# A change to a kernel

A Trainium2 kernel in raw Bass. Each change is traced through the code before it is run; then its result is given, and at the end why.

## The inputs

From the reference program:

~~~python
D_MODEL = 1024
BATCH = 1
SEQ = 256
DEPTH = 1
MEM_LEN = 256
RMS_EPS = 1e-6
SB_HEADS = 16
SB_HEAD_DIM = 64
SB_WIDTH = SB_HEADS * SB_HEAD_DIM
SB_BLOCK = 128
SSM_EXPAND = 2
SSM_INNER = SSM_EXPAND * D_MODEL
SSM_HEAD_DIM = 64
SSM_HEADS = SSM_INNER // SSM_HEAD_DIM
SSM_GROUPS = 4
SSM_STATE = 128
SSM_CONV = 4
SSM_CHUNK = 128
SSM_CONV_DIM = SSM_INNER + 2 * SSM_GROUPS * SSM_STATE
XA_HEADS = 4
XA_HEAD_DIM = D_MODEL // XA_HEADS
FFN_HIDDEN = ((8 * D_MODEL + 767) // 768) * 256
IN_SIZES = (SB_WIDTH, SB_WIDTH, SB_WIDTH, SSM_INNER, SSM_CONV_DIM, SSM_HEADS, D_MODEL, D_MODEL)
IN_WIDTH = 3 * SB_WIDTH + SSM_INNER + SSM_CONV_DIM + SSM_HEADS + 2 * D_MODEL
DEPTH_2 = 2
N_MIXERS = 3
HEAD_DIM = 64
N_MIX_HEADS = 12
MIX_WIDTH = N_MIX_HEADS * HEAD_DIM
N_MEM_HEADS = 4
MEM_WIDTH = N_MEM_HEADS * HEAD_DIM
OUT_WIDTH = MIX_WIDTH + MEM_WIDTH
Q_BLOCK = 128
MLA_Q_RANK = 256
MLA_KV_RANK = 128
MLA_NOPE_DIM = 64
MLA_ROPE_DIM = 32
MLA_V_DIM = 64
ROPE_THETA = 10000.0
def setup_inputs(seed=0):
    out = dict(first_inputs(seed))
    for name, value in second_inputs(seed + 1).items():
        if name != "x":
            out[name + "_2"] = value
    return out
def setup_inputs(seed=0):
    import zlib
    import numpy as np
    out = dict(_drawn_inputs(seed))
    spreads = {}
    factors = {'conv_b': 5.692,
     'g_ssm_norm': 3.977,
     'g_post_mix': 3.158,
     'g_pre_xa': 4.147,
     'g_mem': 2.731,
     'g_post_xa': 3.94,
     'g_pre_ffn': 3.745,
     'g_post_ffn': 5.345,
     'norm_mix_2': 3.481,
     'mem_norm_2': 8.0,
     'mem_q_gain_2': 8.0,
     'mem_k_gain_2': 8.0,
     'fox_q_gain_2': 8.0,
     'fox_k_gain_2': 8.0,
     'mla_qa_norm_2': 8.0,
     'mla_kva_norm_2': 5.242,
     'mla_q_gain_2': 8.0,
     'mla_k_gain_2': 8.0,
     'ffn_conv_b_2': 8.0}
    for name, (base, spread) in spreads.items():
        noise = np.random.default_rng([zlib.crc32(name.encode()), seed]).standard_normal(out[name].shape)
        drawn = base * np.exp(spread * noise) if base else spread * noise
        out[name] = jnp.asarray(drawn.astype(out[name].dtype))
    for name, factor in factors.items():
        out[name] = (out[name] * factor).astype(out[name].dtype)
    return out
~~~

## The kernel

This version passes the check below. Parts that the changes do not touch are left out, as marked.

~~~python
from contextlib import ExitStack
import math
import concourse.bass as bass
from concourse import mybir
F32 = mybir.dt.float32
F32R = mybir.dt.float32r
I32 = mybir.dt.int32
ALU = mybir.AluOpType
ACT = mybir.ActivationFunctionType
AX = mybir.AxisListType.X
P = 128
SEQ = 256
MT = SEQ // P
# ... lines 14 to 18 left out
NEG = -1.0e30
SB_HEADS, SB_DIM = 16, 64
STICK = SB_HEADS // 2
SSM_INNER, SSM_HEADS, SSM_HD, SSM_GROUPS, SSM_STATE = 2048, 32, 64, 4, 128
XBC = SSM_INNER + 2 * SSM_GROUPS * SSM_STATE
GH = SSM_HEADS // SSM_GROUPS
# ... lines 25 to 36 left out
MEM_W = MEM_HEADS * HD
# ... lines 38 to 42 left out
Q_RANK, KV_RANK, ROPE = 256, 128, 32
QK = HD + ROPE
# ... lines 45 to 70 left out
    def at(self, *key):
        assert key not in self.counts, (self.name, key)
        self.n += 1
        self.counts[key] = self.n * self.unit
        return self.sem, self.unit
    def by(self, *key):
        return self.sem, self.unit if self.known is None else self.known[key]
class Kernel:
# ... lines 79 to 84 left out
    def memory(self):
        nc = self.nc
        self.top = -(-nc.sbuf_base // 64) * 64
# ... lines 88 to 90 left out
        self.X_both = self.sb("x", [P, 2, KD, SEQ], F32R)
        self.X = [self.X_both[:, part, :, :] for part in range(2)]
        x_lo_at = self.top - 4 * KD * SEQ
        y_hi_at = self.top
# ... lines 95 to 102 stand in the diff
        self.diag_at = self.top
        self.diag = self.sb("diag", [P, 2, MT, P])
        self.squares = self.sb("squares", [P, 16])
        self.parts = self.sb("norm_parts", [P, 20])
        self.head_cols = self.sb("head_cols", [P, 16])
        self.bcast = self.sb("bcast", [P, 4, 32])
# ... lines 109 to 111 left out
        self.memory_kv_at = self.top
        self.memory_kv = self.sb("memory_kv", [P, MT, 2 * MEM_W])
        self.memory_rstd = self.sb("memory_rstd", [P, MT, MEM_HEADS])
        self.psum_a, self.psum_b, self.psum_c = (
            self.ctx.enter_context(nc.psum_tensor(n, [P, w], F32)) for n, w in (("psum_a", 1024), ("psum_b", 1024), ("psum_c", 2048)))
        self.stage = self.put("stage", [P, 5, P], y_hi_at)
# ... lines 118 to 124 stand in the diff
        self.b_n = self.put("b_n", [P, 2, P], y_hi_at + 14336)
        self.normed_rows = self.put("normed_rows", [P, MT, D], y_hi_at + half)
        self.junk_rows = self.put("junk_rows", [P, MT, D], y_lo_at + half)
        at = self.top = -(-self.top // 128) * 128
# ... lines 129 to 135 left out
        self.dts = self.put("dts", [P, 5, MT, SSM_HEADS], at + 32768)
        self.conv = self.put("conv", [P, 2, 4, SEQ], at + 34048)
        self.cb = self.put("cb", [P, 2, MT, P], self.diag_at)
        self.late = self.put("late", [P, 2, GW], self.memory_kv_at)
# ... lines 140 to 166 left out
        self.cum_rows = self.put("fox_cum_rows", [P, SEQ], at + 37440, F32R)
# ... lines 168 to 187 left out
        self.lat_rope_t = self.put("mla_rope_t", [P, 2, 2, SEQ], at + 31232)
        self.q_raw = self.put("mla_queries_raw", [P, MT, 4 * ROPE], at + 35328)
        self.lat_prob = self.put("mla_prob", [P, 2, 2, 512], x_hi_at)
        self.lat_prob_t = self.put("mla_prob_t", [P, 2, 512], x_lo_at)
# ... lines 192 to 198 stand in the diff
        return tensor
    def put(self, name, shape, offset, dt=F32):
        return self.nc.alloc_sbuf_tensor_at(name, shape, dt, offset=offset)
    def weights(self):
# ... lines 203 to 284 left out
        self.before = {name: UNITS[j - 2] for j, (name, _) in enumerate(UNITS) if j >= 2}
        del self.before["fmq"], self.before["fvf"]
        self.col_of, at = {}, 0
# ... lines 288 to 292 left out
    def semaphores(self, known):
        def new(name, unit=1):
            s = Signal(self.nc, self.ctx, name, known, unit)
            self.signals.append(s)
            return s
# ... lines 298 to 301 left out
        self.rounded, self.split, self.used = new("rounded"), new("split"), new("used")
        self.arrived_first = new("arrived_first", 16)
        self.rounded_part, self.split_part = new("rounded_part"), new("split_part")
        self.masks, self.cols_turned, self.cols_in, self.scaled_gains = (new(n) for n in ("masks", "cols_turned", "cols_in", "scaled_gains"))
        self.out_act, self.out_dve = new("out_act"), new("out_dve")
        (self.norm_sq_act, self.norm_sq_dve, self.norm_mean, self.norm_root, self.scaled_act, self.scaled_dve, self.turned, self.hi_made,
         self.lo_made) = (new(n) for n in ("norm_sq_act", "norm_sq_dve", "norm_mean", "norm_root", "norm_scaled_act", "norm_scaled_dve", "turned",
                                           "hi_made", "lo_made"))
        self.part_made, self.norm_part, self.post_part = new("part_made"), new("norm_part"), new("post_part")
        self.res_added, self.post_sq_act, self.post_gain_dve, self.post_sums, self.post_mean, self.post_root = (
            new(n) for n in ("res_added", "post_sq_act", "post_gain_dve", "post_sums", "post_mean", "post_root"))
        (self.stick_z, self.stick_min, self.stick_exp, self.stick_ln, self.stick_max, self.stick_logs, self.stick_s, self.stick_wt,
         self.stick_wm, self.stick_o, self.stick_hi, self.stick_lo) = (new("stick_" + n) for n in (
             "z", "min", "exp", "ln", "max", "logs", "s", "wt", "wm", "o", "hi", "lo"))
        self.dt_act, self.dt_dve, self.conv_act, self.conv_dve, self.conv_silu, self.xs_turned, self.xs_act, self.xs_dve = (
# ... lines 317 to 326 stand in the diff
        self.gate_made = new("gate_made")
        self.merge_made, self.merge_hi, self.merge_lo = (new("merge_" + n) for n in ("made", "hi", "lo"))
        self.rot_step, self.rot_made = new("rot_step"), new("rot_made")
        self.qk_in_v, self.rope_step_pool = new("sm_qk_in_v"), new("hd_rope_pool")
        (self.qk_turned, self.qk_in, self.scored, self.masked, self.peaked, self.peak_in, self.exped, self.inverse, self.normed,
         self.p_turned, self.p_in, self.weighed, self.o_hi, self.o_lo) = (new("sm_" + n) for n in (
# ... lines 333 to 360 left out
def sync_program(k):
# ... lines 362 to 364 left out
    for p, (key, parts) in enumerate(k.pieces):
# ... lines 366 to 368 left out
        if p == 0:
            _, nk, n, src = parts[0]
            dst = k.raw[:, s, 0:nk * n].rearrange("p (k n) -> p k n", n=n)
            sp.dma_start(dst[:, 0:2, :], src[:, 0:2, :]).then_inc(*k.arrived_first.at())
            sp.dma_start(dst[:, 2:4, :], src[:, 2:4, :]).then_inc(*k.arrived[s].at(*key, 0))
            continue
        for off, nk, n, src in parts:
            dst = k.raw[:, s, 0:nk * n].rearrange("p (k n) -> p k n", n=n)[:, :, off:off + src.shape[2]]
            sp.dma_start(dst, src).then_inc(*k.arrived[s].at(*key, off))
# ... lines 378 to 387 left out
def dve_split(k, n=2):
    dve = k.nc.vector
    for p in range(k.dve_split_at, min(k.dve_split_at + n, len(k.pieces))):
# ... lines 391 to 393 left out
        dve.tensor_tensor(k.w_lo[:, s, 0:size], k.raw[:, s, 0:size], k.w_hi[:, s, 0:size].bitcast(F32),
                          ALU.subtract).then_inc(*k.split.at(*key))
# ... lines 396 to 400 left out
    at = slice(n * j // of, n * (j + 1) // of)
# ... lines 402 to 411 left out
def act_split_quarter(k, h):
    act, first = k.nc.scalar, k.act_split_at == 0
    key, s, at = quarter_of(k, k.act_split_at, h)
# ... lines 415 to 420 left out
def dve_split_quarter(k, h, in_one=False):
    dve = k.nc.vector
    key, s, at = quarter_of(k, k.dve_split_at, h)
    dve.wait_ge(*(k.rounded.by(*key) if in_one else k.rounded_part.by(*key, h)))
    dve.tensor_tensor(k.w_lo[:, s, at], k.raw[:, s, at], k.w_hi[:, s, at].bitcast(F32), ALU.subtract).then_inc(
# ... lines 426 to 437 left out
    before, engines = k.before.get(unit, ("", ""))
# ... lines 439 to 458 left out
    for half, j in enumerate(pieces):
# ... lines 460 to 471 left out
def pe_natural_half(k, ps, key, act_in, n, half, after=None):
# ... lines 473 to 484 left out
    for half in range(2):
        pe_natural_half(k, k.bank[unit], (unit, half), act_in, n, half, after)
def act_copy_out(k, unit, dst, scale=1.0):
# ... lines 488 to 490 left out
def dve_copy_out(k, unit, dst, scale=1.0):
# ... lines 492 to 494 left out
def act_norm(k, tag, src, which=0):
    at = 8 + 4 * which
    k.nc.scalar.activation(k.junk_rows[:, 0, :], src[:, 0, :], ACT.Square, accum_out=k.squares[:, at:at + 1]).then_inc(*k.norm_sq_act.at(tag))
def dve_norm_sums(k, tag, src, which=0):
    dve, at = k.nc.vector, 8 + 4 * which
# ... lines 500 to 506 left out
    pool, at = k.nc.gpsimd, 8 + 4 * which
    pool.wait_ge(*k.norm_mean.by(tag))
    pool.tensor_tensor(k.squares[:, at + 2:at + 4], k.squares[:, at:at + 2], k.half_neg[:, 0:2], ALU.pow).then_inc(*k.norm_root.at(tag))
def dve_norm_scale(k, tag, src, which=0):
    dve, at = k.nc.vector, 8 + 4 * which
    dve.wait_ge(*k.norm_root.by(tag))
    dve.tensor_scalar(k.normed_rows[:, 1, :], src[:, 1, :], k.squares[:, at + 3:at + 4], None, ALU.mult).then_inc(*k.scaled_dve.at(tag))
def act_norm_scale(k, tag, src, which=0):
    act, at = k.nc.scalar, 8 + 4 * which
# ... lines 516 to 531 left out
def pe_turn_by(k, tag, src, diagonal, kd):
    pe = k.nc.tensor
    for j in range(kd):
        ps = quarter(k, j)
        for m in range(MT):
            mm = pe.matmul(ps[:, m * P:(m + 1) * P], src[:, m, j * P:(j + 1) * P], diagonal[:, m, :], start=m == 0, stop=True,
                           skip_group_check=True)
        mm.then_inc(*k.turned.at(tag, j))
def act_turn(k, tag, dst, gain, kd=KD, k_to=0, quarters=False, split_after=None):
    act = k.nc.scalar
    for j in range(kd):
        act.wait_ge(*k.turned.by(tag, j))
        act.activation(dst[0][:, k_to + j, :], quarter(k, j), ACT.Copy,
                       scale=k.cols[:, gain + j:gain + j + 1]).then_inc(*k.hi_made.at(tag, j))
# ... lines 546 to 581 left out
def dve_first_norm(k):
    dve, x = k.nc.vector, k.parts
    def squares(m):
        rows = k.res[:, m, part(1)]
# ... lines 586 to 632 left out
        mm = pe.transpose(quarter(k, j)[:, m * P:(m + 1) * P], k.normed_rows[:, m, j * P:(j + 1) * P], k.ident[:])
# ... lines 634 to 657 left out
def dve_post_parts(k, tag, og, gain):
    dve, x = k.nc.vector, k.parts
    def rows(m, c):
# ... lines 661 to 695 left out
def dve_cross_post(k, halves):
    dve, x = k.nc.vector, k.parts
    def rows(m, c):
# ... lines 699 to 790 left out
        for at in range(0, P, ROPE):
# ... lines 792 to 815 left out
        mm = pe.transpose(ps[:, j * P:j * P + n], k.stage[0:n, j, :], k.ident[0:n, 0:n])
    mm.then_inc(*k.cols_turned.at(tag))
def dve_columns(k, tag, parts, ps):
    dve = k.nc.vector
    first, last = parts[0][0] * P, parts[-1][0] * P + parts[-1][1]
# ... lines 821 to 835 left out
        mm = pe.matmul(z[:, b, SEQ:384], k.k_t[r, j, P:SEQ], k.q_t[r, j, P:SEQ], start=False, stop=False, skip_group_check=True)
# ... lines 837 to 844 left out
        mm = pe.matmul(z[:, b, SEQ:384], k.neg_from[:], L[:, SEQ:384], start=False, stop=True, skip_group_check=True)
# ... lines 846 to 872 left out
def dve_stick_softplus(k, j):
    dve, z, L = k.nc.vector, stick_z(k, j), k.stick_l[:, j % 2, :, :]
    strict = k.strict[:].unsqueeze(1).unsqueeze(1).to_broadcast([P, 2, 2, P])
# ... lines 876 to 881 left out
def dve_stick_weights(k, j):
    dve = k.nc.vector
    strict = k.strict[:].unsqueeze(1).to_broadcast([P, 2, P])
# ... lines 885 to 973 left out
        for half in range(2):
# ... lines 975 to 1013 left out
def pe_dt(k):
    pe, ps = k.nc.tensor, k.bank["dt"]
    for half in range(2):
        pe.wait_ge(*k.split.by("dt", half))
        hi, lo = piece_of(k, ("dt", half), 4, SSM_HEADS)
# ... lines 1019 to 1024 left out
def pe_dt_turn(k):
    pe = k.nc.tensor
    pe.wait_ge(*k.dt_dve.by("rows"))
    for m in range(MT):
        mm = pe.transpose(dt_turn_bank(k)[:, SSM_HEADS * m:SSM_HEADS * (m + 1)], dt_rows(k)[:, m * P:(m + 1) * P],
                          k.ident[0:SSM_HEADS, 0:SSM_HEADS])
    mm.then_inc(*k.dt_turned.at())
def act_dt(k):
    act = k.nc.scalar
    tmp, a = k.dts[:, 2, :, :], k.bcast[:, 1, :]
    act.preload_act_table_set("natural_log_exp_and_others")
    act.activation(a, a, ACT.Exp).then_inc(*k.dt_act.at("a"))
    act.wait_ge(*k.dt_dve.by("min"))
    act.activation(tmp, tmp, ACT.Exp).then_inc(*k.dt_act.at("exp"))
    act.wait_ge(*k.dt_act.by("exp"))
    act.activation(tmp, tmp, ACT.Ln, bias=1.0).then_inc(*k.dt_act.at("ln"))
def dve_dt_sums(k):
    dve, ps = k.nc.vector, k.bank["dt"]
    dve.wait_ge(*k.used.by("dt", 1))
    dve.tensor_reduce(dt_rows(k), ps[0:SSM_HEADS, 0:512].rearrange("p (n t) -> p t n", n=2), AX, ALU.add).then_inc(*k.dt_dve.at("rows"))
def dve_dt(k):
    dve = k.nc.vector
    dt, adt, tmp = (k.dts[:, j, :, :] for j in range(3))
    dve.wait_ge(*k.dt_turned.by())
    for m in range(MT):
        t = dve.tensor_tensor(dt[:, m, :], dt_turn_bank(k)[:, SSM_HEADS * m:SSM_HEADS * (m + 1)], k.bcast[:, 0, :], ALU.add)
    t.then_inc(*k.out_dve.at("dt"))
    dve.wait_ge(*k.out_dve.by("dt"))
    dve.tensor_scalar(tmp, dt, 30.0, None, ALU.min).then_inc(*k.dt_dve.at("min"))
    dve.wait_ge(*k.dt_act.by("ln"))
    dve.tensor_tensor(dt, dt, tmp, ALU.max).then_inc(*k.dt_dve.at("dt"))
    dve.wait_ge(*k.dt_dve.by("dt"))
# ... lines 1057 to 1062 stand in the diff
def act_conv_first(k, unit, u, tile):
    act, ps = k.nc.scalar, k.bank[unit]
    act.wait_ge(*k.used.by(unit, 1))
    for j in range(4):
        t = act.activation(k.conv[:, u, j, :], ps[:, j * SEQ:(j + 1) * SEQ], ACT.Identity,
                           scale=conv_col(k, "conv_w", 3, tile + j), bias=conv_col(k, "conv_b", 0, tile + j))
# ... lines 1069 to 1072 left out
    for half in range(2):
# ... lines 1074 to 1077 left out
    for half in range(2):
# ... lines 1079 to 1089 left out
def pe_turn_back(k, c):
# ... lines 1091 to 1095 left out
    for j in range(4):
        for m in range(MT):
            at = 1024 * u + 512 * m + j * P
            mm = pe.transpose(k.psum_c[:, at:at + P], k.conv[:, u, j, m * P:(m + 1) * P], k.ident[:])
    mm.then_inc(*k.xs_turned.at(c))
def act_turn_back(k, c):
    act, u = k.nc.scalar, c % 2
    act.wait_ge(*k.xs_turned.by(c))
    act.activation(k.y_n[:, 0, c * GW:(c + 1) * GW], k.psum_c[:, 1024 * u:1024 * u + 512], ACT.Copy).then_inc(*k.xs_act.at(c))
def dve_turn_back(k, c):
# ... lines 1106 to 1122 stand in the diff
    act.activation(k.dts[:, 4, 0, :], k.dts[:, 4, 0, :], ACT.Exp).then_inc(*k.cum_exp.at("to_end"))
    act.activation(k.dts[:, 3, :, :], k.dts[:, 3, :, :], ACT.Exp).then_inc(*k.cum_exp.at("eac"))
def ssd_cb():
    return slice(512, 512 + 2 * P)
def ssd_x(k, g):
    return k.y_n[:, :, g * GW:(g + 1) * GW].rearrange("p c (h d) -> p c h d", d=SSM_HD)
def ssd_products(k):
    pe = k.nc.tensor
    for g in range(SSM_GROUPS):
# ... lines 1132 to 1135 left out
        for half in range(2):
# ... lines 1137 to 1148 left out
    for c in range(2):
        unit = f"gs{c}"
        if c == 0:
            pe.wait_ge(*k.ssd_state_in.by(3))
# ... lines 1153 to 1156 left out
        for half in range(2):
# ... lines 1158 to 1167 left out
def pe_ssd_scores(k, g):
    pe = k.nc.tensor
    if g:
        pe.wait_ge(*k.ssd_late.by(g - 1))
        pe.wait_ge(*k.ssd_state_in.by(g - 1))
# ... lines 1173 to 1175 left out
    cb = k.psum_b[:, ssd_cb()]
    for c in range(MT):
        mm = pe.matmul(cb[:, P * c:P * c + P], k.b_t[:, g, P * c:P * c + P], k.c_t[:, g, P * c:P * c + P], start=c == 0, stop=True,
                       skip_group_check=True)
    mm.then_inc(*k.ssd_cb.at(g))
    pe.transpose(k.psum_b[:, 0:P], k.b_t[:, g, 0:P], k.ident[:]).then_inc(*k.ssd_bt.at(g))
def pe_ssd_state(k, g):
    pe = k.nc.tensor
    pe.wait_ge(*k.ssd_bn.by(g))
    pe.wait_ge(*k.ssd_xd.by(g))
    pe.matmul(k.psum_b[:, 0:GW], k.b_n[:, g % 2, :], k.xd[:, :, :].rearrange("p h d -> p (h d)"), start=True,
              stop=True).then_inc(*k.ssd_state.at(g))
def pe_ssd_off(k, g):
    pe = k.nc.tensor
    pe.wait_ge(*k.ssd_state_in.by(g))
    pe.wait_ge(*k.ssd_cbm.by(g))
    pe.matmul(k.psum_b[:, 512:512 + GW], k.c_t[:, g, P:SEQ], k.state[:, :], start=True, stop=True).then_inc(*k.ssd_off.at(g))
def act_ssd_bn(k, g):
    act = k.nc.scalar
    act.wait_ge(*k.ssd_bt.by(g))
    act.activation(k.b_n[:, g % 2, :], k.psum_b[:, 0:P], ACT.Copy).then_inc(*k.ssd_bn.at(g))
def act_ssd_state(k, g):
    act = k.nc.scalar
    act.wait_ge(*k.ssd_state.by(g))
    if g:
        act.wait_ge(*k.ssd_off.by(g - 1))
    act.activation(k.state[:, :], k.psum_b[:, 0:GW], ACT.Copy).then_inc(*k.ssd_state_in.at(g))
def dve_ssd_inputs(k, g):
    dve, u = k.nc.vector, g % 2
    dt = k.dts[:, 0, :, :]
    heads = slice(g * GH, g * GH + GH)
    if g >= 2:
        dve.wait_ge(*k.ssd_own.by(g - 2, 1, 1))
    dve.tensor_tensor(k.xc[:, u, :, :, :], ssd_x(k, g), dt[:, :, heads].unsqueeze(3).to_broadcast([P, MT, GH, SSM_HD]),
                      ALU.mult).then_inc(*k.ssd_xc.at(g))
def dve_ssd_ends(k, g):
    dve, u = k.nc.vector, g % 2
    to_end, heads = k.dts[:, 4, 0, :], slice(g * GH, g * GH + GH)
    dve.wait_ge(*k.cum_exp.by("to_end"))
    dve.wait_ge(*k.ssd_xc.by(g))
    if g:
        dve.wait_ge(*k.ssd_state.by(g - 1))
    dve.tensor_tensor(k.xd[:, :, :], k.xc[:, u, 0, :, :], to_end[:, heads].unsqueeze(2).to_broadcast([P, GH, SSM_HD]),
                      ALU.mult).then_inc(*k.ssd_xd.at(g))
def dve_ssd_scores(k, g):
    dve, u = k.nc.vector, g % 2
    dve.wait_ge(*k.ssd_cb.by(g))
    dve.tensor_tensor(k.cb[:, u, :, :], k.psum_b[:, ssd_cb()].rearrange("p (c t) -> p c t", c=MT),
                      k.upto[:].unsqueeze(1).to_broadcast([P, MT, P]), ALU.mult).then_inc(*k.ssd_cbm.at(g))
def dve_ssd_skip(k, g):
    heads = slice(g * GH, g * GH + GH)
    skip = k.bcast[:, 2, heads].unsqueeze(1).unsqueeze(3).to_broadcast([P, MT, GH, SSM_HD])
    k.nc.vector.tensor_tensor(ssd_x(k, g), ssd_x(k, g), skip, ALU.mult).then_inc(*k.ssd_skip.at(g))
def dve_ssd_late(k, g):
    dve, u = k.nc.vector, g % 2
    eac = k.dts[:, 3, :, :]
    dve.wait_ge(*k.ssd_off.by(g))
    dve.wait_ge(*k.cum_exp.by("eac"))
    dve.tensor_tensor(k.late[:, u, :].rearrange("p (h d) -> p h d", d=SSM_HD),
                      k.psum_b[:, 512:512 + GW].rearrange("p (h d) -> p h d", d=SSM_HD),
                      eac[:, 1, g * GH:g * GH + GH].unsqueeze(2).to_broadcast([P, GH, SSM_HD]), ALU.mult).then_inc(*k.ssd_late.at(g))
    dve.wait_ge(*k.ssd_late.by(g))
# ... lines 1238 to 1271 stand in the diff
def pe_ssd_own(k, n):
    (g, c, q), pe = ssd_steps()[n], k.nc.tensor
    pe.wait_ge(*k.ssd_decay.by(g, c, q))
    pe.wait_ge(*k.ssd_xc.by(g))
    if g >= 1:
# ... lines 1277 to 1283 stand in the diff
    (g, c, q), dve = ssd_steps()[n], k.nc.vector
    if q:
        x_c = k.y_n[:, c, g * GW:(g + 1) * GW]
        dve.wait_ge(*k.ssd_own.by(g, c, q))
        dve.wait_ge(*k.ssd_kept.by(g))
        dve.tensor_tensor(x_c, k.psum_c[:, 512 * c:512 * c + 512], x_c, ALU.add).then_inc(*k.ssd_y.at(g, c))
# ... lines 1290 to 1354 left out
def dve_ssd(k):
# ... lines 1356 to 1375 left out
    for n in range(16):
# ... lines 1377 to 1395 left out
        if g and s == 2:
            dve_z_norm(k, g - 1)
        if n in (3, 4, 7, 8, 12, 15):
# ... lines 1399 to 1411 stand in the diff
    act.wait_ge(*k.used.by(unit, 1))
    if g >= 2:
        act.wait_ge(*k.z_sq.by(g - 2, 1))
    for m in range(MT):
        act.activation(k.gated[:, u, m, :], k.bank[unit][:, 512 * m:512 * m + 512], ACT.Tanh, scale=0.5).then_inc(*k.z_tanh.at(g, m))
# ... lines 1417 to 1447 left out
def pool_z(k, g):
    pool, u = k.nc.gpsimd, g % 2
    pool.wait_ge(*k.z_mean.by(g))
    pool.tensor_tensor(k.small[:, 8 * u + 2:8 * u + 4], k.small[:, 8 * u:8 * u + 2], k.half_neg[:, 0:2], ALU.pow).then_inc(*k.z_root.at(g))
# ... lines 1452 to 1462 left out
    at = k.col_of["g_ssm_norm"] + g * 4 + j
    return [y[:, g * 4 + j, :] for y in k.Y], k.psum_c[:, 1024 * (g % 2) + j * SEQ:1024 * (g % 2) + (j + 1) * SEQ], k.cols[:, at:at + 1]
def act_z_turn(k, g):
    act = k.nc.scalar
    act.wait_ge(*k.z_turned.by(g))
    for j in range(4):
        (hi, _), src, gain = z_part(k, g, j)
        act.activation(hi, src, ACT.Copy, scale=gain).then_inc(*k.z_hi.at(g, j))
def dve_z_turn(k, g):
    dve = k.nc.vector
    for bank in range(2):
        dve.wait_ge(*k.z_hi.by(g, 2 * bank + 1))
        for j in (2 * bank, 2 * bank + 1):
            (hi, lo), src, gain = z_part(k, g, j)
            dve.scalar_tensor_tensor(out=lo, in0=src, scalar=gain, in1=hi.bitcast(F32), op0=ALU.mult,
                                     op1=ALU.subtract).then_inc(*k.z_lo.at(g, j))
# ... lines 1479 to 1491 left out
def dve_ssm_merge(k, c):
# ... lines 1493 to 1495 left out
    for j in range(2):
# ... lines 1497 to 1503 left out
        dve.tensor_tensor(k.X[1][:, tiles, :], g, k.X[0][:, tiles, :].bitcast(F32), ALU.subtract).then_inc(*k.merge_lo.at(c, j))
# ... lines 1505 to 1510 left out
def dve_rotary(k):
# ... lines 1512 to 1523 left out
    for dst, turn in ((k.rotary[:, 1, :, :], 0.0), (k.rotary[:, 0, :, :], 0.25)):
# ... lines 1525 to 1527 left out
        src = ang
        for part in two_pi:
# ... lines 1530 to 1532 left out
            src = red
# ... lines 1534 to 1546 left out
def dve_peaks(k, i, b, peak, causal):
    dve, sc = k.nc.vector, score_of(k, b)
    dve.wait_ge(*k.scored.by(i, b))
    if causal:
        d = sc[:, 0:384].rearrange("p (b t) -> p b t", t=P)[:, 0:3:2, :]
        dve.tensor_tensor(d, d, k.causal[:].unsqueeze(1).to_broadcast([P, 2, P]), ALU.add).then_inc(*k.masked.at(i, b))
        dve.wait_ge(*k.masked.by(i, b))
    for m, (lo, hi) in enumerate(row_parts(causal)):
# ... lines 1555 to 1561 left out
    for m, (lo, hi) in enumerate(row_parts(causal)):
        act.activation(prob[:, b, lo:hi], sc[:, lo:hi], ACT.Exp, bias=peak[:, b, m:m + 1],
                       accum_out=total[:, b, m:m + 1]).then_inc(*k.exped.at(i, b, m))
def dve_normalize(k, i, b, prob, total, causal):
# ... lines 1566 to 1569 left out
    for m, (lo, hi) in enumerate(row_parts(causal)):
        dve.tensor_scalar(prob[:, b, lo:hi], prob[:, b, lo:hi], total[:, b, m:m + 1], None, ALU.mult).then_inc(*k.normed.at(i, b, m))
# ... lines 1572 to 1574 left out
    for j, at in enumerate([0, P, SEQ] if causal else [0, SEQ, P, SEQ + P]):
        mm = pe.transpose(ps[:, j * P:(j + 1) * P], prob[:, b, at:at + P], k.ident[:])
# ... lines 1577 to 1679 left out
        (hi, _), o = cross_out(k, i, b)
# ... lines 1681 to 1698 left out
        (hi, lo), o = cross_out(k, i, b)
# ... lines 1700 to 1703 left out
def pe_gate_up_first(k, ps, w, after):
    pe = k.nc.tensor
    pe.wait_ge(*k.hi_made.by(after, 0))
    for j in range(2):
        hi, lo = (x[:, 0, j * P:(j + 1) * P] for x in w)
# ... lines 1709 to 1711 left out
    for j in range(2):
        pe.matmul(ps[:, 512 * j + SEQ:512 * j + 512], w[0][:, 0, j * P:(j + 1) * P], k.X[1][:, 0, :], start=False, stop=False,
                  skip_group_check=True)
    pe_turn_late(k, after, 0)
def pe_gate_up(k, tag, h, after=None):
# ... lines 1717 to 1723 left out
    for kt in range(1 if after else 0, KD):
        if after:
            pe.wait_ge(*k.lo_made.by(after, kt))
        hi, lo = ([x[:, kt, j * P:(j + 1) * P] for j in range(2)] for x in w)
# ... lines 1728 to 1756 left out
        mm = three(k, k.psum_c[:, D * m + 512 * n:D * m + 512 * n + 512], [x[:, u, m * P:(m + 1) * P] for x in k.hid],
                   [x[:, 512 * n:512 * n + 512] for x in w], False, True)
# ... lines 1759 to 1763 left out
    ps, at = ((b, 0), (b, 512), (c, 0), (c, D), (c, 512), (c, D + 512))[j % 6]
# ... lines 1765 to 1831 left out
    at = k.col_of[name] + (layer * 6 + tap * 2 + j if name == "ffn_conv_w_2" else layer * 2 + j) * FT + h
# ... lines 1833 to 1950 left out
        mm = three(k, (k.psum_a, k.psum_b)[c][:, 512 * m:512 * m + 512], [y[:, kt, m * P:(m + 1) * P] for y in k.Y],
                   [x[:, kt, :] for x in piece_of(k, key, 4, 512)], False, True)
# ... lines 1953 to 1964 left out
    for at in (0, 32, 64, 96):
# ... lines 1966 to 2019 left out
    _, n, at = fox_rows(k, unit)
# ... lines 2021 to 2029 left out
    dst, n, at = fox_rows(k, unit)
# ... lines 2031 to 2046 left out
def act_fox_gate(k):
    act, tmp = k.nc.scalar, k.gate[:, 1, :, :]
# ... lines 2049 to 2051 left out
    act.activation(tmp, tmp, ACT.Ln, bias=1.0).then_inc(*k.fox_gate_act.at("ln"))
def dve_fox_gate(k):
    dve = k.nc.vector
    logf, tmp = (k.gate[:, j, :, :] for j in range(2))
# ... lines 2056 to 2063 left out
def dve_fox_logs(k):
    dve = k.nc.vector
    logf, tmp = (k.gate[:, j, :, :] for j in range(2))
# ... lines 2067 to 2082 left out
    for at in (0, 64):
# ... lines 2084 to 2088 left out
    for at in (32, 96):
# ... lines 2090 to 2092 left out
class FoxPair:
    def __init__(self, k, n):
# ... lines 2095 to 2097 left out
        self.before = ("fox", n - 1)
# ... lines 2099 to 2104 left out
        else:
# ... lines 2106 to 2109 left out
            src, at = (k.fv, P * i) if i < 4 else (k.ft, P * (i - 4))
# ... lines 2111 to 2127 left out
    for j, rows in enumerate((x.q, x.kk)[:1 if x.memory else 2]):
# ... lines 2129 to 2142 left out
def pe_fox_scores(k, n):
# ... lines 2144 to 2148 left out
    for m, (lo, hi) in enumerate(x.parts):
        for b in range(2):
            r = slice(64 * b, 64 * b + 64)
            mm = pe.matmul(x.score[b][:, lo:hi], x.queries[r, P * m:P * m + P], x.keys[r, 0:hi - lo], start=m == 0, stop=x.memory,
                           skip_group_check=True)
# ... lines 2154 to 2157 left out
    for lo, hi in x.parts:
# ... lines 2159 to 2162 left out
    for b in range(2):
        pe.matmul(diagonal_of(x.score[b]), k.ident_r[:], k.causal_r[:].unsqueeze(1).to_broadcast([P, 2, P]), start=False, stop=True,
                  skip_group_check=True).then_inc(*k.scored.at(x.key, b))
# ... lines 2166 to 2169 left out
        for m, (lo, hi) in enumerate(x.parts):
# ... lines 2171 to 2177 left out
        for m, (lo, hi) in enumerate(x.parts):
# ... lines 2179 to 2187 left out
        for m, (lo, hi) in enumerate(x.parts):
# ... lines 2189 to 2193 left out
        for j, at in enumerate([0, SEQ, P, SEQ + P] if x.memory else [0, P, SEQ]):
# ... lines 2195 to 2238 left out
        for half in range(2):
# ... lines 2240 to 2244 left out
def natural_tiles(k, ps, key, act_in, n, k0, nk, first, count, rounds=False, after=None, part_of=None, quarters=False, by_rows=False):
# ... lines 2246 to 2500 left out
    for j, (at, n) in enumerate(((0, Q_RANK), (Q_RANK, KV_RANK))):
# ... lines 2502 to 2505 left out
    at = Q_RANK + KV_RANK
# ... lines 2507 to 2525 left out
    for j, (at, n) in enumerate(((0, Q_RANK), (Q_RANK, KV_RANK))):
# ... lines 2527 to 2531 left out
    for j, (at, n) in enumerate(((0, Q_RANK), (Q_RANK, KV_RANK))):
# ... lines 2533 to 2554 left out
def rotate(k, engine, step, key, x, heads):
    x1, x2 = x[:, :, :, 0:16], x[:, :, :, 16:32]
    c, s = (k.rotary[:, j, :, :].unsqueeze(2).to_broadcast([P, MT, heads, 16]) for j in range(2))
    tmp = [k.rotated[:, :, j, 0:heads * 16].rearrange("p m (h d) -> p m h d", h=heads) for j in range(4)]
# ... lines 2559 to 2563 left out
def dve_rope_keys(k):
# ... lines 2565 to 2571 left out
    tmp = rotate(k, dve, k.rope_step, "k", k.k_r[:, :, :].unsqueeze(2), 1)
# ... lines 2573 to 2576 left out
def pool_rope_queries(k, g):
# ... lines 2578 to 2580 left out
    tmp = rotate(k, pool, k.rope_step_pool, q, k.q_raw[:, :, :].rearrange("p m (h d) -> p m h d", d=ROPE), 4)
    for m in range(MT):
        for x, y, at, op in ((tmp[0], tmp[1], 0, ALU.subtract), (tmp[2], tmp[3], 16, ALU.add)):
# ... lines 2584 to 2586 left out
def act_up_queries(k, g):
# ... lines 2588 to 2594 left out
    heads = ps.rearrange("p m (h d) -> p m h d", d=QK)
# ... lines 2596 to 2653 left out
def act_lat_memory(k):
    act, ps = k.nc.scalar, k.psum_b
    act.wait_ge(*k.used.by("mla1", 0))
    rows = ps[:, :].rearrange("p (m n) -> p m n", m=MT)[:, :, 0:MEM_W]
# ... lines 2658 to 2673 left out
        self.before = ("mla", n - 1)
# ... lines 2675 to 2701 left out
    before = ("mla", 2 * g + 1)
# ... lines 2703 to 2705 left out
    for j, rows in enumerate((k.q_rope, k.k_rope)):
# ... lines 2707 to 2732 left out
    for j, rows in enumerate((x.q, x.kk)[:1 if x.memory else 2]):
# ... lines 2734 to 2744 left out
def pe_lat_scores(k, n):
# ... lines 2746 to 2752 left out
    for m, (lo, hi) in enumerate(x.parts):
        for b in range(2):
            r = slice(64 * b, 64 * b + 64)
            mm = pe.matmul(x.score[b][:, lo:hi], x.queries[r, P * m:P * m + P], x.keys[r, 0:hi - lo], start=m == 0, stop=x.memory,
                           skip_group_check=True)
# ... lines 2758 to 2761 left out
    for m, (lo, hi) in enumerate(x.parts):
        for b in range(2):
            r = slice(64 * b + 32 * x.j, 64 * b + 32 * x.j + 32)
            pe.matmul(x.score[b][:, lo:hi], x.rope[0][r, P * m:P * m + P], x.rope[1][r, 0:hi - lo], start=False, stop=False,
                      skip_group_check=True)
    for b in range(2):
        pe.matmul(diagonal_of(x.score[b]), k.ident_r[:], k.causal_r[:].unsqueeze(1).to_broadcast([P, 2, P]), start=False, stop=True,
                  skip_group_check=True).then_inc(*k.scored.at(x.key, b))
# ... lines 2770 to 2774 left out
        for m, (lo, hi) in enumerate(x.parts):
# ... lines 2776 to 2787 left out
        for m, (lo, hi) in enumerate(x.parts):
# ... lines 2789 to 2792 left out
    for half in range(2):
# ... lines 2794 to 2819 left out
def lat_out(k, c, half, by_rows=False):
# ... lines 2821 to 3039 left out
def tensor_program(k):
    pe, A, B = k.nc.tensor, k.psum_a, k.psum_b
    pe.wait_ge(*k.first_rows.by("g_pre_mix", 0))
    pe.wait_ge(*k.masks.by("ident"))
    pe_columns(k, "first", [(0, 8)], B)
    pe.wait_ge(*k.cols_in.by("first"))
# ... lines 3046 to 3063 left out
    pe.wait_ge(*k.masks.by("freq", 15))
# ... lines 3065 to 3069 left out
    first = turned_tiles(k, "bc0", k.X, 0)
    take(first, 1)
    pe_dt_turn(k)
    take(first, 3)
    take(turned_tiles(k, "bc0", k.X, 1), 4)
    pe_bank(k, "bc1")
    pe_turned(k, "bc1", k.X)
    pe_cum(k)
    for c in range(4):
        pe_bank(k, f"xs{c}")
# ... lines 3080 to 3085 stand in the diff
    for c in range(2):
        pe_ssm(k, c)
    for half in range(2):
        pe.wait_ge(*k.merge_lo.by(half, 1))
# ... lines 3090 to 3096 left out
        pe_turned(k, unit, k.Y, after="mem" if unit == "kx0" else None, late=unit == "kx0")
    pe_turn(k, "xa", range(4))
    pe_bank(k, "vx0")
    for half in range(2):
# ... lines 3101 to 3131 left out
def scalar_program(k):
# ... lines 3133 to 3139 left out
    act.wait_ge(*k.cols_in.by("first"))
    act_turn(k, "mix", k.X, col["g_pre_mix"], quarters=True)
    for name, dst, scale in (("q", k.q_t, SB_DIM ** -0.5), ("k", k.k_t, 1.0)):
# ... lines 3143 to 3156 left out
    act_split(k)
    act.preload_act_table_set("silu_and_others")
    for u, dst in ((0, k.b_t), (1, k.c_t)):
        act_conv_first(k, f"bc{u}", u, 16 + 4 * u)
# ... lines 3161 to 3166 stand in the diff
        act_conv_first(k, f"xs{c}", c % 2, 4 * c)
        act_split(k)
        act_conv_silu(k, f"xs{c}", c % 2, k.conv[:, c % 2, :, :])
        if c:
# ... lines 3171 to 3250 left out
def vector_program(k):
# ... lines 3252 to 3254 left out
    dve.wait_ge(*k.cols_in.by("first"))
    dve_turn(k, "mix", k.X, col["g_pre_mix"], quarters=True)
    for name, dst, scale in (("q", k.q_t, SB_DIM ** -0.5), ("k", k.k_t, 1.0)):
# ... lines 3258 to 3265 left out
    dve.wait_ge(*k.masks.by("freq", 15))
# ... lines 3267 to 3279 left out
    dve_split(k, 1)
    dve.wait_ge(*k.dt_act.by("a"))
    dve_dt(k)
    dve_split(k)
# ... lines 3284 to 3289 stand in the diff
            dve_split(k)
        if c in (1, 2):
            dve_turn_back(k, c - 1)
    dve_ssd(k)
# ... lines 3294 to 3413 left out
~~~

## The check

Each version is built for the chip and then run in the instruction-level simulator with its race detector on. The run must end, and the outputs must be finite and agree with the reference within bounds. A version can fail by a data race, a semaphore race, a deadlock, NaN or inf, wrong values, a read of memory that it has not written, or a refusal by the build. The simulator fills memory that was never written with NaN and refuses most reads of bytes that still belong to an earlier tile.

## Change 1, to the kernel above

~~~diff
--- before.py
+++ after.py
@@ -95,8 +95,10 @@
         self.Y = [self.sb(n, [P, 2 * KD, SEQ], F32R) for n in ("y_hi", "y_lo")]
         y_lo_at = self.top - 8 * KD * SEQ
         self.res = self.sb("res", [P, MT, D])
+        masks_at = self.top
         self.ident, self.ones, self.upto, self.beyond, self.neg_from, self.neg_ones, self.strict, self.causal = (
             self.sb(name, [P, P]) for name in ("ident", "ones", "upto", "beyond", "neg_from", "neg_ones", "strict", "causal"))
+        self.step_ident = self.put("step_ident", [P, P], masks_at + 4 * 4 * P, F32R)
         self.half_neg = self.sb("half_neg", [P, 64])
         self.cols = self.sb("cols", [P, 5 * P])
         self.small = self.sb("small", [P, 16])
@@ -118,7 +120,10 @@
         half = 4 * KD * SEQ
         self.stick_l = self.put("stick_l", [P, 2, 2, 384], y_hi_at + half)
         self.stick_w = self.put("stick_w", [P, 2, 2, 384], y_lo_at + half)
-        self.rows = self.put("rows", [P, 2, 4, 4, P], y_lo_at)
+        self.rows = self.put("rows", [P, 4, 4, P], y_lo_at)
+        self.sums_t = self.put("sums_t", [P, 4, SSM_GROUPS, P], y_lo_at + half, F32R)
+        self.sums_s = self.put("sums_s", [P, SSM_GROUPS, P], y_hi_at + 10240, F32R)
+        self.cum_t = [self.put(n, [P, SEQ], o, F32R) for n, o in (("cum_t_hi", y_hi_at + 15360), ("cum_t_lo", self.memory_kv_at + 2048))]
         self.xc = self.put("xc", [P, 2, MT, GH, SSM_HD], y_hi_at)
         self.xd = self.put("xd", [P, GH, SSM_HD], y_hi_at + 8192)
         self.state = self.put("state", [P, GW], y_hi_at + 12288)
@@ -192,7 +197,8 @@
         self.lat_sq_rows = self.put("mla_squares", [P, MT, 4 * QK + SEQ], y_hi_at + half + 3072)
         self.rotated = self.put("mla_rotated", [P, MT, 4, 64], y_lo_at + half + 3072)
         self.lat_rows = self.put("mla_latent_rows", [P, MT, Q_RANK + KV_RANK], y_lo_at + half + 5120)
-        self.top = at + 42240
+        self.later_r = self.put("later_r", [P, P], at + 42240, F32R)
+        self.top = at + 42752
     def sb(self, name, shape, dt=F32):
         tensor = self.nc.alloc_sbuf_tensor_at(name, shape, dt, offset=self.top)
         self.top += -(-4 * math.prod(shape[1:]) // 32) * 32
@@ -317,10 +323,11 @@
             new(n) for n in ("dt_act", "dt_dve", "conv_act", "conv_dve", "conv_silu", "xs_turned", "xs_act", "xs_dve"))
         self.dt_turned = new("dt_turned")
         self.cum_made, self.cum_exp = new("cum_made"), new("cum_exp")
-        (self.ssd_rows, self.ssd_cb, self.ssd_bt, self.ssd_bn, self.ssd_xc, self.ssd_xd, self.ssd_cbm, self.ssd_state, self.ssd_state_in,
+        self.cum_act, self.cum_dve, self.sums_made, self.sums_in = new("cum_act"), new("cum_dve"), new("sums_made"), new("sums_in", 16)
+        (self.ssd_cb, self.ssd_bt, self.ssd_bn, self.ssd_xc, self.ssd_xd, self.ssd_cbm, self.ssd_state, self.ssd_state_in,
          self.ssd_off, self.ssd_skip, self.ssd_late, self.ssd_kept, self.ssd_seg, self.ssd_exp, self.ssd_decay, self.ssd_own,
          self.ssd_y) = (new("ssd_" + n) for n in (
-             "rows", "cb", "bt", "bn", "xc", "xd", "cbm", "state", "state_in", "off", "skip", "late", "kept", "seg", "exp", "decay",
+             "cb", "bt", "bn", "xc", "xd", "cbm", "state", "state_in", "off", "skip", "late", "kept", "seg", "exp", "decay",
              "own", "y"))
         self.z_tanh, self.z_read, self.z_gated, self.z_sq, self.z_mean, self.z_root, self.z_norm, self.z_turned, self.z_hi, self.z_lo = (
             new("z_" + n) for n in ("tanh", "read", "gated", "sq", "mean", "root", "norm", "turned", "hi", "lo"))
@@ -1057,6 +1064,11 @@
     for m in range(MT):
         dve.scalar_tensor_tensor(out=adt[:, m, :], in0=dt[:, m, :], scalar=-1.0, in1=k.bcast[:, 1, :], op0=ALU.mult,
                                  op1=ALU.mult).then_inc(*k.dt_dve.at("adt", m))
+    for m in range(MT):
+        by_step = tmp[:, m, :].rearrange("p (q h g) -> p g q h", q=2, h=4)
+        dve.scalar_tensor_tensor(out=by_step, in0=dt[:, m, :].rearrange("p (g q h) -> p g q h", g=SSM_GROUPS, q=2), scalar=-1.0,
+                                 in1=k.bcast[:, 1, :].rearrange("p (g q h) -> p g q h", g=SSM_GROUPS, q=2), op0=ALU.mult,
+                                 op1=ALU.mult).then_inc(*k.dt_dve.at("adt_turned", m))
 def conv_col(k, name, tap, j):
     at = k.col_of[name] + tap * (XBC // P) + j
     return k.cols[:, at:at + 1]
@@ -1106,17 +1118,33 @@
     dve, u = k.nc.vector, c % 2
     dve.wait_ge(*k.xs_turned.by(c))
     dve.tensor_copy(k.y_n[:, 1, c * GW:(c + 1) * GW], k.psum_c[:, 1024 * u + 512:1024 * u + 1024]).then_inc(*k.xs_dve.at(c))
+def cum_rows(k):
+    return k.psum_c[0:SSM_HEADS, P:P + SEQ]
 def pe_cum(k):
     pe, adt = k.nc.tensor, k.dts[:, 1, :, :]
-    pe.wait_ge(*k.dt_dve.by("adt", 1))
+    pe.wait_ge(*k.dt_dve.by("adt_turned", 1))
     for c in range(MT):
         pe.matmul(k.psum_c[:, 32 * c:32 * c + 32], k.upto[:], adt[:, c, :], start=c == 0, stop=True, skip_group_check=True)
+    for c in range(MT):
+        pe.matmul(cum_rows(k)[:, P * c:P * c + P], k.dts[:, 2, c, :], k.upto[:], start=False, stop=True, skip_group_check=True)
     pe.matmul(k.psum_c[:, 64:96], k.beyond[:], adt[:, 0, :], start=False, stop=True, skip_group_check=True).then_inc(*k.cum_made.at())
 def act_cum(k):
     act = k.nc.scalar
     act.wait_ge(*k.cum_made.by())
     act.activation(k.dts[:, 3, :, :], k.psum_c[:, 0:64].rearrange("p (c h) -> p c h", c=MT), ACT.Copy)
     act.activation(k.dts[:, 4, 0, :], k.psum_c[:, 64:96], ACT.Copy).then_inc(*k.cum_exp.at("copied"))
+def act_cum_rows(k):
+    act = k.nc.scalar
+    act.activation(k.cum_t[0][0:SSM_HEADS, :], cum_rows(k), ACT.Copy).then_inc(*k.cum_act.at("hi"))
+    act.wait_ge(*k.used.by("att1", 1))
+    act.activation(k.sums_s[:, :, :], k.neg_ones[:].unsqueeze(1).to_broadcast([P, SSM_GROUPS, P]), ACT.Copy)
+    act.activation(k.step_ident[:, :], k.ident[:], ACT.Copy)
+    act.activation(k.later_r[:, :], k.strict[:], ACT.Copy, scale=-NEG).then_inc(*k.cum_act.at("ones"))
+def dve_cum_rows(k):
+    dve = k.nc.vector
+    dve.wait_ge(*k.cum_act.by("hi"))
+    dve.tensor_tensor(k.cum_t[1][0:SSM_HEADS, :], cum_rows(k), k.cum_t[0][0:SSM_HEADS, :].bitcast(F32),
+                      ALU.subtract).then_inc(*k.cum_dve.at("lo"))
 def act_cum_exp(k):
     act = k.nc.scalar
     act.wait_ge(*k.cum_exp.by("copied"))
@@ -1238,34 +1266,49 @@
     dve.wait_ge(*k.ssd_skip.by(g))
     x_1 = k.y_n[:, 1, g * GW:(g + 1) * GW]
     dve.tensor_tensor(x_1, x_1, k.late[:, u, :], ALU.add).then_inc(*k.ssd_kept.at(g))
-def pool_ssd_rows(k, g):
-    pool, u, adt = k.nc.gpsimd, g % 2, k.dts[:, 1, :, :]
-    if g >= 2:
-        pool.wait_ge(*k.ssd_own.by(g - 2, 1, 1))
-    for c in range(MT):
-        for q in range(2):
-            heads = adt[:, c, g * GH + 4 * q:g * GH + 4 * q + 4].unsqueeze(2).to_broadcast([P, 4, P])
-            pool.tensor_tensor(k.rows[:, u, 2 * c + q, :, :], k.upto[:].unsqueeze(1).to_broadcast([P, 4, P]), heads,
-                               ALU.mult).then_inc(*k.ssd_rows.at(g, c, q))
+def step_rows(n, at=0, count=10):
+    return slice(32 * (n % 4) + at, 32 * (n % 4) + at + count)
+def pool_ssd_heads(k):
+    pool = k.nc.gpsimd
+    pool.wait_ge(*k.masks.by("ident"))
+    for n in range(4):
+        r, at = step_rows(n, 0, 8), 32 * n
+        first, second = (k.ident[r, at + 4 * j:at + 4 * j + 4].unsqueeze(2).to_broadcast([8, 4, SSM_GROUPS * P]) for j in range(2))
+        pool.tensor_tensor(k.sums_t[r, :, :, :].rearrange("p h g t -> p h (g t)"), first, second, ALU.add).then_inc(*k.sums_made.at("t", n))
+def pool_ssd_sums(k):
+    pool = k.nc.gpsimd
+    pool.wait_ge(*k.cum_act.by("ones"))
+    pool.wait_ge(*k.cum_dve.by("lo"))
+    for n in range(4):
+        c, q = n // 2, n % 2
+        for j in range(2):
+            src = k.cum_t[j][16 * q:16 * q + 16, P * c:P * c + P]
+            pool.dma_start(k.sums_t[step_rows(n, 8 + j, 1), :, :, :].rearrange("p h g t -> p (h g) t"), src).then_inc(*k.sums_in.at("t", n, j))
+            pool.dma_start(k.sums_s[step_rows(n, 4 * j, 4), :, :], src).then_inc(*k.sums_in.at("s", n, j))
 def ssd_seg(k, q):
     return k.psum_c[:, 1024 + 512 * q:1536 + 512 * q]
 def ssd_steps():
     return [(g, c, q) for g in range(SSM_GROUPS) for c in range(MT) for q in range(2)]
 def pe_ssd_decay(k, n):
     (g, c, q), pe = ssd_steps()[n], k.nc.tensor
-    pe.wait_ge(*k.ssd_rows.by(g, c, q))
+    if n == 0:
+        pe.wait_ge(*k.sums_in.by("s", 3, 1))
+        pe.wait_ge(*k.sums_made.by("t", 3))
     if n >= 2:
         pe.wait_ge(*k.ssd_exp.by(*ssd_steps()[n - 2]))
-    pe.matmul(ssd_seg(k, q), k.beyond[:], k.rows[:, g % 2, 2 * c + q, :, :].rearrange("p h t -> p (h t)"), start=True,
-              stop=True).then_inc(*k.ssd_seg.at(g, c, q))
+    r, seg = step_rows(n), ssd_seg(k, q).rearrange("p (h t) -> p h t", h=4)
+    pe.matmul(seg, k.later_r[:, :], k.step_ident[:, :].unsqueeze(1).to_broadcast([P, 4, P]), start=True, stop=False)
+    pe.matmul(seg, k.sums_s[r, g, :], k.sums_t[r, :, g, :], start=False, stop=True).then_inc(*k.ssd_seg.at(g, c, q))
 def act_ssd_decay(k, n):
     (g, c, q), act = ssd_steps()[n], k.nc.scalar
     act.wait_ge(*k.ssd_seg.by(g, c, q))
-    act.activation(k.rows[:, g % 2, 2 * c + q, :, :], ssd_seg(k, q).rearrange("p (h t) -> p h t", h=4),
-                   ACT.Exp).then_inc(*k.ssd_exp.at(g, c, q))
+    if g:
+        act.wait_ge(*k.ssd_own.by(g - 1, c, q))
+    act.activation(k.rows[:, n % 4, :, :], ssd_seg(k, q).rearrange("p (h t) -> p h t", h=4),
+                   ACT.Exp, scale=-1.0).then_inc(*k.ssd_exp.at(g, c, q))
 def dve_ssd_decay(k, n):
     (g, c, q), dve = ssd_steps()[n], k.nc.vector
-    r = k.rows[:, g % 2, 2 * c + q, :, :]
+    r = k.rows[:, n % 4, :, :]
     dve.wait_ge(*k.ssd_exp.by(g, c, q))
     dve.wait_ge(*k.ssd_cbm.by(g))
     dve.tensor_tensor(r, r, k.cb[:, g % 2, c, :].unsqueeze(1).to_broadcast([P, 4, P]), ALU.mult).then_inc(*k.ssd_decay.at(g, c, q))
@@ -1277,7 +1320,7 @@
         pe.wait_ge(*k.ssd_y.by(g - 1, c))
     for h in range(4):
         at = 512 * c + (4 * q + h) * SSM_HD
-        mm = pe.matmul(k.psum_c[:, at:at + SSM_HD], k.rows[:, g % 2, 2 * c + q, h, :], k.xc[:, g % 2, c, 4 * q + h, :],
+        mm = pe.matmul(k.psum_c[:, at:at + SSM_HD], k.rows[:, n % 4, h, :], k.xc[:, g % 2, c, 4 * q + h, :],
                        start=q == 0 and h == 0, stop=True, skip_group_check=True)
     mm.then_inc(*k.ssd_own.at(g, c, q))
 def dve_ssd_own(k, n):
@@ -1399,13 +1442,9 @@
             dve_split(k, 1)
 def gpsimd_ssd(k):
     k.nc.gpsimd.wait_ge(*k.used.by("att1", 1))
-    k.nc.gpsimd.wait_ge(*k.dt_dve.by("adt", 1))
-    pool_ssd_rows(k, 0)
-    pool_ssd_rows(k, 1)
-    pool_ssd_rows(k, 2)
-    pool_z(k, 0)
-    pool_ssd_rows(k, 3)
-    for g in (1, 2, 3):
+    pool_ssd_heads(k)
+    pool_ssd_sums(k)
+    for g in range(SSM_GROUPS):
         pool_z(k, g)
 def act_z_tanh(k, g):
     unit, act, u = f"z{g}", k.nc.scalar, g % 2
@@ -3080,6 +3119,7 @@
         pe_turned(k, f"xs{c}", k.X)
         if c == 1:
             pe.wait_ge(*k.cum_exp.by("copied"))
+            pe.wait_ge(*k.cum_dve.by("lo"))
         if c:
             pe_turn_back(k, c - 1)
     pe_ssd(k)
@@ -3161,6 +3201,7 @@
         act_split(k)
         act_conv_silu(k, f"bc{u}", u, dst)
     act_cum(k)
+    act_cum_rows(k)
     for c in range(4):
         if c >= 2:
             act.wait_ge(*k.xs_turned.by(c - 2))
@@ -3284,6 +3325,7 @@
     for u in range(2):
         dve_conv(k, f"bc{u}", u, 16 + 4 * u)
         dve_split(k)
+    dve_cum_rows(k)
     for c in range(4):
         dve_conv(k, f"xs{c}", c % 2, 4 * c)
         if c < 3:
~~~

### Trace

1. The hunks in order.
- memory, masks: `step_ident` [P,P] F32R at `masks_at + 2048`.
- memory, Y region: `rows` shrinks to [P,4,4,P]. New are `sums_t`, `sums_s` and `cum_t` hi/lo.
- `later_r` at `at + 42240`; top grows by 512 bytes.
- Signals: `ssd_rows` goes; `cum_act`, `cum_dve`, `sums_made` and `sums_in` (unit 16) come.
- `dve_dt`: a permuted adt is written into `tmp` (`dts[:,2]`).
- `pe_cum`: two matmuls into psum_c columns 128:384, partitions 0:32.
- `act_cum_rows`, `dve_cum_rows`: the hi/lo pair, the -1 fill, the identity copy and the mask copy.
- The Pool multiplications become `pool_ssd_heads` plus 16 DMAs. PE decay becomes two matmuls; exp gets scale -1; rows slot is `n % 4`.
- Call sites: a `cum_dve` wait at c==1, and the new calls on ACT and DVE.

2. Bytes. Each mask is 512 bytes, so offset 2048 is index 4, `neg_from`. Y tensors are 16384 bytes and half is 8192.
- y_hi: xc 0..8192, xd 8192..10240, sums_s 10240..12288, state 12288..14336, b_n 14336..15360, cum_t hi 15360..16384. These are disjoint.
- y_lo: rows 0..8192, sums_t 8192..16384. Disjoint.
- cum_t lo sits at memory_kv+2048..3072, inside `late[:,1]`.
The space growth is 512 bytes and the total cannot be formed from the printed lines.

3. Is the permutation right? `"p (q h g) -> p g q h"` puts head 8g+4q+h at 16q+4h+g. The output has three free dimensions with steps 1, 16, 4. Inputs view 32 heads as (g q h), same shape. The write overlays `tmp`, whose last reader is the `max`; `dve.wait_ge(*k.dt_dve.by("dt"))` closes that. PE now waits for `("adt_turned", 1)`, the later increment of the same DVE counter, so adt is covered too.

4. PSUM in `pe_cum`. All outputs lie in bank 0. Only the first matmul has start=True; it clears the bits of the whole bank over all quadrants, as the Trainium skill's PSUM page states. The new outputs (columns 128:256 and 256:384, quadrant 0) find clear bits and overwrite; columns 64:96 are untouched by them. `lhsT` [128,32] and `upto` [128,128] give cum[head,t]. The increment is on the last matmul, and matmuls complete in order.

5. Readers of that bank. ACT waits `cum_made`, reads three times, then increments "hi". DVE waits "hi" before its read, so ACT and DVE do not meet on the bank. Could PE overwrite it? `pe_turn_back(0)` writes psum_c 0..1024 at c==1, and `pe.wait_ge(*k.cum_dve.by("lo"))` precedes it. "copied" itself does not cover the cum_rows reads; the new line does.

6. Could ACT block at `used.by("att1", 1)`? It stands before `act_conv_first` for xs0, so att1 must be earlier on PE than anything needing the xs evacuation. The PE lines that issue att1 are left out. The printed order supports it being earlier: `act_cum_rows` follows the bc work. Nothing printed places att1 later. DVE's wait for "hi" comes after its bc1 conv, which ACT needed, and "hi" precedes the att1 wait, so no cycle appears there.

7. The constants. `sums_s` is filled with neg_ones and `step_ident` replaces neg_from, whose printed readers are stick matmuls. The att1 wait covers these and stick_l's bytes. `later_r` = 1e30·strict. All are outputs written as F32R. Broadcast reads on ACT use [P,4,128], three dimensions in all.

8. `pool_ssd_heads`, n=0: r=0:8, ident columns 0:4 plus 4:8; row i gets 1 where i==h or i==h+4. n=3: r=96:104, columns 96:100 plus 100:104, same pattern. Starts are 0, 32, 64, 96. Output [8,4,512] and inputs [8,4,512] agree. Pool holds the att1 wait in `gpsimd_ssd`, which covers stick_w.

9. DMAs. For n=0, j=0, src is cum_t[0:16, 0:128]; the t destination is partition 8 viewed (h g) t = 16×128; the s destination is partitions 0:4, g, 128. Row 4h+g matches both. n=3: src partitions 16:32, columns 128:256; destinations 104, 105 and 96:104. Partitions are stepped only by dim 0. Shapes [16,128] and [4,4,128] differ with equal element counts; the Trainium skill does not say whether a builder minds. Both sides are declared F32R; a float32r destination counts as a cast, and these DMAs are issued from Pool, which may cast. "ones" orders the fill before the s DMAs; "lo" orders cum_t.

10. PE wait at n==0. `sums_in` ends at 16·16=256, and the key ("s",3,1) is the sixteenth `at`, so the wait needs every increment; shared in-flight completion cannot meet it early. `sums_made` ("t",3) is the fourth. ACT's step_ident and later_r come through "ones", which the Pool awaited before those DMAs. cum_t lo has therefore been read before decay 0 runs; late[1] is written behind `ssd_off(1)`. The exact order in `pe_ssd` is left out, but off(1) depends on the g=1 scores, which wait for `ssd_late(0)`.

11. The value. Rows 0..7 give cum_s[h] hi+lo; rows 8,9 give -1·cum_t hi/lo. So seg = cum_s - cum_t, and exp with scale -1 is exp(cum_t - cum_s), equal to the old sum over s<r<=t. For s>t: later_r.T @ I = 1e30·strict[t,s]. The stick code puts keys on partitions and queries on columns, strict being key<query, so strict[t,s]=1 for t<s. exp(-1e30)=0, so no inf meets the cb mask's zero. Without this term the positive exponents could overflow.

12. Operands of decay: K=128 start=True stop=False over 512 columns (one bank), then K=10 at row 32(n%4), start=False. Both pairs are F32R, the second's moving step 512 elements between h. The first covers the full bank, so bits are set and the second adds. Can the second collide with it as another row tile? The measured hazard is between row tiles of one tiling mode; the first matmul occupies all row groups. No failure follows from the stated rule.

13. Rows slots. n=0..3 write slots 0..3 once used att1 is past on ACT. n=4 (g=1,c=0,q=0) waits own(0,0,0), n=15 waits own(2,1,1), exactly n-4. DVE follows exp; own reads `n % 4` too. PE decay n+2 waits exp n, which needs own n-4; a cycle needs a PE lead of at least 6 steps. The loop is left out, but it was paced by two seg banks. The removed Pool wait own(g-2,1,1) is replaced by these; Pool no longer reads adt.

14. Forecast. No certain fault is found. The riskiest new accesses are the bank 0 cum_rows reads, closed by the `cum_dve` "lo" wait, and the sums read, closed by the full count 256. The residual risk lies in the hidden place of att1 on PE and in hidden tenants of the new bytes. The version should pass.

Verdict before the run: it passes the check (chance of passing: 79 in 100).

### Result

The version passed the check. It also gave the right result on a Trainium2 chip.

## Why change 1 passed

A near version produced NaN or inf:

~~~text
NonfiniteError: dt.float32@psum_c_set+1024:[[2048, 128], [1, 512]]_acted has 1853 nonfinite elements, 2.82745361328125%
~~~

From that version to this one:

~~~diff
--- before.py
+++ after.py
@@ -96,6 +96,8 @@
         y_lo_at = self.top - 8 * KD * SEQ
         self.res = self.sb("res", [P, MT, D])
+        masks_at = self.top
         self.ident, self.ones, self.upto, self.beyond, self.neg_from, self.neg_ones, self.strict, self.causal = (
             self.sb(name, [P, P]) for name in ("ident", "ones", "upto", "beyond", "neg_from", "neg_ones", "strict", "causal"))
+        self.step_ident = self.put("step_ident", [P, P], masks_at + 4 * 4 * P, F32R)
         self.half_neg = self.sb("half_neg", [P, 64])
         self.cols = self.sb("cols", [P, 5 * P])
@@ -196,5 +198,6 @@
         self.rotated = self.put("mla_rotated", [P, MT, 4, 64], y_lo_at + half + 3072)
         self.lat_rows = self.put("mla_latent_rows", [P, MT, Q_RANK + KV_RANK], y_lo_at + half + 5120)
-        self.top = at + 42240
+        self.later_r = self.put("later_r", [P, P], at + 42240, F32R)
+        self.top = at + 42752
     def sb(self, name, shape, dt=F32):
         tensor = self.nc.alloc_sbuf_tensor_at(name, shape, dt, offset=self.top)
@@ -1135,5 +1138,7 @@
     act.activation(k.cum_t[0][0:SSM_HEADS, :], cum_rows(k), ACT.Copy).then_inc(*k.cum_act.at("hi"))
     act.wait_ge(*k.used.by("att1", 1))
-    act.activation(k.sums_s[:, :, :], k.neg_ones[:].unsqueeze(1).to_broadcast([P, SSM_GROUPS, P]), ACT.Copy).then_inc(*k.cum_act.at("ones"))
+    act.activation(k.sums_s[:, :, :], k.neg_ones[:].unsqueeze(1).to_broadcast([P, SSM_GROUPS, P]), ACT.Copy)
+    act.activation(k.step_ident[:, :], k.ident[:], ACT.Copy)
+    act.activation(k.later_r[:, :], k.strict[:], ACT.Copy, scale=-NEG).then_inc(*k.cum_act.at("ones"))
 def dve_cum_rows(k):
     dve = k.nc.vector
@@ -1292,7 +1297,7 @@
     if n >= 2:
         pe.wait_ge(*k.ssd_exp.by(*ssd_steps()[n - 2]))
-    r = step_rows(n)
-    pe.matmul(ssd_seg(k, q).rearrange("p (h t) -> p h t", h=4), k.sums_s[r, g, :], k.sums_t[r, :, g, :], start=True,
-              stop=True).then_inc(*k.ssd_seg.at(g, c, q))
+    r, seg = step_rows(n), ssd_seg(k, q).rearrange("p (h t) -> p h t", h=4)
+    pe.matmul(seg, k.later_r[:, :], k.step_ident[:, :].unsqueeze(1).to_broadcast([P, 4, P]), start=True, stop=False)
+    pe.matmul(seg, k.sums_s[r, g, :], k.sums_t[r, :, g, :], start=False, stop=True).then_inc(*k.ssd_seg.at(g, c, q))
 def act_ssd_decay(k, n):
     (g, c, q), act = ssd_steps()[n], k.nc.scalar
@@ -1307,6 +1312,5 @@
     dve.wait_ge(*k.ssd_exp.by(g, c, q))
     dve.wait_ge(*k.ssd_cbm.by(g))
-    dve.scalar_tensor_tensor(out=r, in0=r, scalar=3.0e38, in1=k.cb[:, g % 2, c, :].unsqueeze(1).to_broadcast([P, 4, P]), op0=ALU.min,
-                             op1=ALU.mult).then_inc(*k.ssd_decay.at(g, c, q))
+    dve.tensor_tensor(r, r, k.cb[:, g % 2, c, :].unsqueeze(1).to_broadcast([P, 4, P]), ALU.mult).then_inc(*k.ssd_decay.at(g, c, q))
 def pe_ssd_own(k, n):
     (g, c, q), pe = ssd_steps()[n], k.nc.tensor
~~~

The risk is the exponent for pairs with source s later than target t. `sums_s` and `sums_t` give cum_s - cum_t for every pair, and `ACT.Exp, scale=-1.0` turns it into exp(cum_t - cum_s). Since adt carries `scalar=-1.0`, cum falls with time, so for t<s the exponent is positive and can overflow. The old product of `k.beyond` and masked rows never formed these positive sums.

`pe.matmul(seg, k.later_r[:, :], ...)` against `step_ident` adds 1e30 exactly where t<s. The second matmul, with `start=False`, accumulates on it, and exp(-1e30) is 0. Where t>=s it adds 0. The constant is finite, so its product with the identity's zeros is 0, not NaN.

The near version lacked this matmul. Its message names an activation result from `psum_c` column 1024, width 512, which is `ssd_seg` for q=0: 1853 of 65536 elements, or 2.83%. Its `ALU.min` with `3.0e38` came only in the DVE instruction after that activation, too late for a check on the activation's own result. That rule comes from the message; the overflow comes from the code. The near version on a chip is not run; the clamp before the multiplication by `k.cb` would likely have hidden an inf there.

The trace in hindsight. The forecast was right. Step 11 decided it: it derived the sign of the exponent, the index order of `later_r` and the zero after exp, and said that without this term the exponents "could overflow", which the near run shows. Recounted: 16 DMAs times 16 give 256, slot reuse is n-4, and n=15 waits own(2,1,1).

Left-out lines carried step 6 (place of att1 on PE), step 10 (order in `pe_ssd`), step 13 (the PE lead) and the direction of `strict` in step 11. Step 9 left the differing DMA shapes open. The pass settles these for the simulator and the build; the chip run shows a right result there, without proving every order. Step 14 ranked the bank 0 reads and the sums read as riskiest, rather than the overflow.

To carry over. When a decay computed from masked partial sums is rewritten as exp of a difference of cumulative sums, check the sign of the exponent in the half that is masked later, and, where it can overflow, that a finite bias or a clamp comes before the exp; a clamp or mask after it leaves the overflowed result of the exp itself nonfinite, which the simulator reports.
